# A change to a kernel

A Trainium2 kernel in raw Bass. Each change is traced through the code before it is run; then its result is given, and at the end why.

## The inputs

From the reference program:

~~~python
D_MODEL = 2048
BATCH = 1
SEQ = 256
DEPTH = 1
DEC_BATCH = 1
DEC_SEQ = 256
PAST_LEN = 128
HEAD_DIM = 128
NA_HEADS = 8
GQA_Q_HEADS = 8
GQA_KV_HEADS = 2
GRID_W = 64
NA_ROWS_MAX = 8
NA_COLS = 16
NA_QCOL_BLOCK = 16
NA_KCOL_BLOCK = NA_QCOL_BLOCK + NA_COLS
Q_BLOCK = 128
ROPE_THETA = 10000.0
PLE_DIM = 256
D_FF = -(-8 * D_MODEL // (3 * 256)) * 256
RMS_EPS = 1e-6
NEG_INF = -1e30
NA_WIDTH = NA_HEADS * HEAD_DIM
GQA_Q_WIDTH = GQA_Q_HEADS * HEAD_DIM
GQA_KV_WIDTH = GQA_KV_HEADS * HEAD_DIM
IN_COLS = 3 * NA_WIDTH + GQA_Q_WIDTH + 2 * GQA_KV_WIDTH + 2 * D_MODEL
kernel_name = "hybrid_natten_gqa_sandwich_encoder"
_drawn_inputs = setup_inputs
def setup_inputs(seed: int = 0) -> dict:
    key = jax.random.key(seed)
    ks = jax.random.split(key, 24)
    f32 = jnp.float32
    def w(k, shape, fan_in):
        return jax.random.normal(k, shape, f32) * fan_in ** -0.5
    def gain(k, shape):
        return 1.0 + 0.1 * jax.random.normal(k, shape, f32)
    return {
        "x_prompt": jax.random.normal(ks[0], (BATCH, SEQ, D_MODEL), f32),
        "x_sample": jax.random.normal(ks[1], (DEC_BATCH, DEC_SEQ, D_MODEL), f32),
        "p_prompt": jax.random.normal(ks[2], (DEPTH, BATCH, SEQ, PLE_DIM), f32),
        "p_sample": jax.random.normal(ks[3], (DEPTH, DEC_BATCH, DEC_SEQ, PLE_DIM), f32),
        "g_pre_mix": gain(ks[4], (DEPTH, D_MODEL)),
        "w_in": w(ks[5], (DEPTH, D_MODEL, IN_COLS), D_MODEL),
        "rpb": 0.1 * jax.random.normal(ks[6], (DEPTH, NA_HEADS, 2 * NA_ROWS_MAX - 1, 2 * NA_COLS - 1), f32),
        "g_q": gain(ks[7], (DEPTH, HEAD_DIM)),
        "g_k": gain(ks[8], (DEPTH, HEAD_DIM)),
        "w_branch_a": w(ks[9], (DEPTH, NA_WIDTH, D_MODEL), NA_WIDTH),
        "w_branch_b": w(ks[10], (DEPTH, GQA_Q_WIDTH, D_MODEL), GQA_Q_WIDTH),
        "w_out": w(ks[11], (DEPTH, D_MODEL, D_MODEL), D_MODEL),
        "g_post_mix": gain(ks[12], (DEPTH, D_MODEL)),
        "g_pre_ffn": gain(ks[13], (DEPTH, D_MODEL)),
        "w_ffn_in": w(ks[14], (DEPTH, D_MODEL, 2 * D_FF), D_MODEL),
        "w_ffn_out": w(ks[15], (DEPTH, D_FF, D_MODEL), D_FF),
        "g_post_ffn": gain(ks[16], (DEPTH, D_MODEL)),
        "w_ple": w(ks[17], (DEPTH, PLE_DIM, D_MODEL), PLE_DIM),
        "w_ple_gate": w(ks[18], (DEPTH, D_MODEL, D_MODEL), D_MODEL),
        "g_ple": gain(ks[19], (DEPTH, D_MODEL)),
    }
def setup_inputs(seed=0):
    import zlib
    import numpy as np
    out = dict(_drawn_inputs(seed))
    spreads = {}
    factors = {}
    for name, (base, spread) in spreads.items():
        noise = np.random.default_rng([zlib.crc32(name.encode()), seed]).standard_normal(out[name].shape)
        drawn = base * np.exp(spread * noise) if base else spread * noise
        out[name] = __import__('jax').numpy.asarray(drawn.astype(out[name].dtype))
    for name, factor in factors.items():
        out[name] = (out[name] * factor).astype(out[name].dtype)
    return out
~~~

## The kernel

This version passes the check below. Parts that the changes do not touch are left out, as marked.

~~~python
from contextlib import ExitStack
import numpy as np
import concourse.bass as bass
from concourse import mybir
F32 = mybir.dt.float32
F32R = mybir.dt.float32r
ALU = mybir.AluOpType
ACT = mybir.ActivationFunctionType
AX_X = mybir.AxisListType.X
P = 128
T = 512
GROUPS = 2
S = T // GROUPS
TT = T // P
# ... lines 15 to 23 left out
DF = 5632
FT = DF // P
CH = 4
# ... lines 27 to 31 left out
HALF = 8
# ... lines 33 to 44 left out
N_EMBED_A = N_OUT + KT
N_FFN = N_EMBED_A + 1
# ... lines 47 to 59 left out
FB = D // T
WIDE_BANKS = (4, 0, 4, 0)
IN_BANKS = (6, 7, 2, 3, 4, 5, 0, 1)
# ... lines 63 to 85 left out
    half = DH // 2
# ... lines 87 to 108 left out
def build(nc, xT, x_tok, pT, gains, gain_rows, gains_qk, w_in, rpb, w_branch_a, w_branch_b, w_out, w_ffn_in, w_ffn_out,
          w_ple, w_ple_gate, rope_cos, rope_sin, rope_rot, flip, col_mask, ident, y):
    ctx = ExitStack()
    with ctx:
# ... lines 113 to 115 left out
        R_O = R_Q + 64 * KB
        R_W = R_O + 32 * KB
# ... lines 118 to 164 left out
        resid = at("resid", R_O, [P, TT, FB, T])
# ... lines 166 to 173 left out
        gain_in = at("gain_in", R_Q + 24 * KB, [P, FB, T])
# ... lines 175 to 192 left out
        w_raw = at("w_raw", R_W, [P, 2, HALF, P])
# ... lines 194 to 196 left out
        w_four = (tuple(at(name, R_O + off * KB, [P, HALF, P])[:] for name, off in (
# ... lines 198 to 226 left out
        resid_dram = nc.dram_tensor("resid_dram", [P, TT, FB, T], F32, kind="Internal")
        pad_dram = nc.dram_tensor("pad_dram", [HEADS * (2 * NA_ROWS_MAX - 1), PADC], F32, kind="Internal")
        def sem(name):
            return ctx.enter_context(nc.semaphore(name))
# ... lines 231 to 235 left out
        raw_landed = [sem("raw_landed0"), sem("raw_landed1")]
        hi_ready = sem("hi_ready")
        lo_ready = sem("lo_ready")
# ... lines 239 to 319 left out
        four_landed = [[sem(f"{name}_landed{par}") for name in ("a11", "a12", "a21", "a22")] for par in range(2)]
# ... lines 321 to 324 left out
        nat_gained = sem("nat_gained")
        nat_d = sem("nat_d")
# ... lines 327 to 335 left out
        h_ready = sem("h_ready")
        turned_h = sem("turned_h")
        resid_hi_ready = sem("resid_hi_ready")
        resid_lo_ready = sem("resid_lo_ready")
        h_squared = sem("h_squared")
        embed_half = sem("embed_half")
# ... lines 342 to 348 stand in the diff
        hid_landed = [sem(f"hid_landed{i}") for i in range(6)]
        out_read = sem("out_read")
        ffn_read = sem("ffn_read")
# ... lines 352 to 358 left out
        y_ready = sem("y_ready")
        y_stored = sem("y_stored")
        w_in_v = w_in.rearrange("(k p) n -> p k n", p=P)
# ... lines 362 to 368 stand in the diff
        x_v = xT.rearrange("(k p) t -> p k t", p=P)
        p_v = pT.rearrange("(k p) t -> p k t", p=P)
        x_tok_v = x_tok.rearrange("(t p) (f c) -> p t f c", p=P, c=T)
# ... lines 372 to 374 left out
        def _(sp):
            def fetch(n, half, src, shape=None):
                sp.wait_ge(lo_ready, 2 * n + half + 1)
                dst = w_raw[:, half] if shape is None else w_raw[:, half].rearrange("p s c -> p (s c)").rearrange(
                    "p (k c) -> p k c", k=shape)
                sp.dma_start(dst, src).then_inc(raw_landed[half], 16)
            def fetch_tall(n, view, col):
                for half in range(2):
                    fetch(n, half, view[:, half * HALF:(half + 1) * HALF, bass.ds(col, P)])
            for i, (first, end) in enumerate(X_PARTS):
                sp.dma_start(x_f[:, first:end], x_v[:, first:end]).then_inc(x_landed[i], 16)
                if i == 0:
                    fetch_tall(0, w_in_v, C_KB)
# ... lines 388 to 393 left out
            for j in range(KV):
                n0 = j * GROUP_UNITS
                if j:
                    fetch_tall(n0, w_in_v, C_KB + j * DH)
                fetch_tall(n0 + 1, w_in_v, C_VB + j * DH)
                with sp.Fori(1, PER_KV + 1) as r:
                    n = r * HEAD_UNITS + (n0 + 2 - HEAD_UNITS)
                    h = j * PER_KV - 1
                    fetch_tall(n, w_in_v, r * DH + (C_QB + h * DH))
                    fetch_tall(n + 1, w_in_v, r * DH + (C_KA + h * DH))
                    fetch_tall(n + 2, w_in_v, r * DH + (C_QA + h * DH))
                    fetch_tall(n + 3, w_in_v, r * DH + (C_VA + h * DH))
                    for i in range(2):
                        fetch_tall(n + 4 + i, w_in_v, r * 2 * P + (C_GA + (2 * h + i) * P))
                    for i in range(2):
                        fetch_tall(n + 6 + i, w_in_v, r * 2 * P + (C_GB + (2 * h + i) * P))
# ... lines 410 to 418 left out
            with sp.Fori(1, KT // 2) as i:
                for slot in range(2):
                    n = i * 2 + (N_BRANCH + slot)
                    fetch(n, 0, wa_v[:, :, bass.ds(i * 2 * P + slot * P, P)])
                    fetch(n, 1, wb_v[:, :, bass.ds(i * 2 * P + slot * P, P)])
                    sp.wait_ge(unit_read, n)
                    sp.dma_start(gate_in[:, slot], gate_dram.ap()[bass.ds(i * 2 + slot, 1)].rearrange(
# ... lines 426 to 430 left out
            def spread_gain(i, dst):
                sp.dma_start(dst[:].rearrange("p f c -> p (f c)"), gain_rows[i:i + 1].to_broadcast([P, D])).then_inc(
                    gain_landed[i], 16)
# ... lines 434 to 436 left out
            spread_gain(MIX, gain_post)
            sp.dma_start(p_f[:], p_v).then_inc(p_landed, 16)
            for i in range(2, FB * 4):
                fetch_wide(N_OUT + i, wo_v, i % 4, i // 4)
                if i in (4, 6, 8, 10):
                    t = (i - 4) // 2
                    sp.dma_start(resid[:, t], x_tok_v[:, t]).then_inc(resid_landed, 16)
# ... lines 444 to 453 stand in the diff
                    k = k0 + 4 * kq + 2 * half
                    fetch(N_FO + j, half, wf_v[:, k:k + 2, fb * T:(fb + 1) * T], 2)
            def fetch_hidden(c, first, end):
                k0 = FO_CHUNKS[c][0]
                for g in range(first, end):
                    last = k0 + 4 * g + 3
                    for slot in range(2):
                        sp.wait_ge(hid_stored[slot], 16 * ((last - slot) // 2 + 1))
                    dst = (hid_c, hid_d)[c % 2][:, 4 * g:4 * g + 4].bitcast(F32)
# ... lines 463 to 472 stand in the diff
                    if free is None:
                        sp.wait_ge(lo_ready, p * PRODUCTS + (H_SEVEN + 3 + last_op - 2 * PRODUCTS))
                    else:
                        free(kind)
# ... lines 477 to 487 stand in the diff
                sp.wait_ge(nat_d, 4)
                if kind == 3:
                    sp.wait_ge(lo_ready, H_SEVEN + 2)
                if kind == 1:
# ... lines 492 to 504 left out
            for j in range(FT):
# ... lines 506 to 517 left out
                    fetch_hidden(2, j - 14, j - 13)
                if j == 26:
                    sp.wait_ge(unit_done, plain(N_FO + 24))
                if 26 <= j < 28:
# ... lines 522 to 528 stand in the diff
                    sp.dma_start(p_f[:], p_v).then_inc(p_landed, 16)
                    spread_gain(FFN, gain_ffn)
            fetch_embed(N_EMBED_B, 8)
            for kq in range(2):
                fetch_wide(N_PLE + kq, wg_v, kq, 0)
            sp.wait_ge(unit_done, plain(N_EMBED_B) + 1)
            spread_gain(PLE_N, gain_ple)
            sp.wait_ge(embed_stored, 32)
            sp.wait_ge(h_ready, TT * FB + 2 * TT)
# ... lines 538 to 547 left out
        def _(pool):
# ... lines 549 to 554 left out
            for k in range(X_SQ_BY_ACT):
# ... lines 556 to 558 left out
                nc.gpsimd.tensor_tensor(x_sq[:, k], x_f[:, k], x_f[:, k], ALU.mult).then_inc(x_sq_p, 1)
# ... lines 560 to 573 left out
        def _(act):
            def split_hi(n, par, half, free=True):
                act.wait_ge(raw_landed[half], 16 * plain(n) + 16)
                nc.scalar.copy(w_hi[:, 2 * par + half], w_raw[:, half]).then_inc(hi_ready, 1)
# ... lines 578 to 608 left out
            for h in range(HEADS):
                for rl in range(2):
                    first = (h * rows + NA_ROWS_MAX - 1 - 2 - rl) * PADC
                    act.dma_start(bias_flipped[rl * GRID:(rl + 1) * GRID, h],
                                  bass.AP(pad_dram, first, [[1, GRID], [PADC, E_ROWS], [1, GRID]])).then_inc(
# ... lines 614 to 627 left out
            def exps(ready, value, src, which, scale, done):
                act.wait_ge(ready, value)
                for t in range(TT):
                    ins = nc.scalar.activation(probs[:, t], src[:, t], ACT.Exp, bias=neg_top[:, which, t:t + 1],
                                               scale=scale, accum_out=psum_p[:, which, t:t + 1])
                    ins.then_inc(done, 1)
# ... lines 634 to 729 left out
            def square_h(t):
                act.wait_ge(h_ready, TT * FB)
                if t:
                    act.wait_ge(h_squared, t)
                nc.scalar.activation(sums[:, 0].rearrange("p f c -> p (f c)"),
                                     resid[:, t].rearrange("p f c -> p (f c)"), ACT.Square,
                                     accum_out=ssq_h[:, t:t + 1]).then_inc(h_squared, 1)
            act.wait_ge(gained, TT * FB)
            embed_first(0)
            for k in range(KT):
                high(0, k, TURN_A_BANKS)
                if k == 1:
                    act.wait_ge(unit_done, N_EMBED_A + 1)
                    embed_tile(0, 1, 0)
                if k in (1, 2, 3):
# ... lines 745 to 754 stand in the diff
            next_hi(N_FFN, N_FFN % 2)
            square_h(3)
            act.wait_ge(embed_read, 2 * TT)
            for f in range(2):
                act.dma_start(embed_dram.ap()[f], embed[:, f]).then_inc(embed_stored, 16)
            def store_hidden(f, slot):
                act.wait_ge(hid_lo_ready, f + 1)
                dst = hid_dram.ap()[f:f + 1] if isinstance(f, int) else hid_dram.ap()[bass.ds(f, 1)]
                act.dma_start(dst.rearrange("k p a t -> p (k a t)"),
                              hid_st[:, slot].rearrange("p a t -> p (a t)").bitcast(F32)).then_inc(hid_stored[slot], 16)
            def d_high(w):
# ... lines 766 to 769 left out
                if w == 6:
                    act.wait_ge(nat_gained, 4)
                dst = act_hi[:, 2 * g:2 * g + 2, S:] if o == 3 else (d1, t2, d2)[o][:, 2 * g:2 * g + 2, 0]
                nc.scalar.copy(dst, bank[:, D_BANKS[w]].rearrange("p (k t) -> p k t", k=2)).then_inc(d_hi_ready, 1)
            def product_high(p, q, j):
                par, (n_sum, kind) = q % 2, PRODUCT_FROM[j]
                if n_sum:
                    act.wait_ge(w_summed, p * 4 + n_sum)
                else:
                    act.wait_ge(four_landed[par][kind], p * 8 + (16 - 8 * par))
                src = w_sum if kind is None else w_four[par][kind]
                nc.scalar.copy(w_hi[:, (H_SEVEN + PRODUCTS * q + j) % 4], src).then_inc(hi_ready, 1)
            for i in range(CH):
                n = N_FFN + 2 * i
                par = n % 2
                if 0 < i < CH - 1:
                    next_hi(n, par)
                elif i:
# ... lines 788 to 797 left out
                if i:
                    store_hidden(i - 1, (i - 1) % 2)
                    act.wait_ge(unit_done, n + 2)
                    if i < CH - 1:
# ... lines 802 to 890 left out
        def _(dve):
            def split_lo(n, par, half):
                dve.wait_ge(hi_ready, 2 * n + half + 1)
                nc.vector.tensor_tensor(w_lo[:, 2 * par + half], w_raw[:, half],
                                        w_hi[:, 2 * par + half].bitcast(F32), ALU.subtract).then_inc(lo_ready, 1)
# ... lines 896 to 902 left out
            def diagonal(q, first=False):
# ... lines 904 to 906 left out
                nc.vector.tensor_tensor(diag[:], ident_t[:].unsqueeze(1).to_broadcast([P, TT, P]),
                                        rs[:].unsqueeze(2).to_broadcast([P, TT, P]), ALU.mult).then_inc(norm_diag, 1)
            def evacuate(n, par, dst):
                dve.wait_ge(unit_done, n + 1)
                nc.vector.tensor_tensor(dst, bank[:, par], rstd[:], ALU.mult).then_inc(unit_read, 1)
            nc.vector.memset(top[:], 0.0).then_inc(lo_ready, 1)
            nc.vector.memset(neg_top[:], 0.0).then_inc(lo_ready, 1)
            nc.vector.memset(inv_p[:], 0.0).then_inc(unit_read, 1)
            dve.wait_ge(gains_landed, 32)
            def x_lo(k):
                dve.wait_ge(x_hi_ready, k + 1)
                nc.vector.scalar_tensor_tensor(act_lo[:, k], x_f[:, k], g_t[:, G_PRE, k:k + 1],
                                               act_hi[:, k].bitcast(F32), ALU.mult, ALU.subtract).then_inc(x_lo_ready, 1)
# ... lines 920 to 955 left out
            def low_part(e, g):
                dve.wait_ge(qk_hi_ready, e + 1)
                nc.vector.scalar_tensor_tensor(qk_lo[:], qk_raw[:], gqk_t[:, g:g + 1], qk_hi[:].bitcast(F32),
                                               ALU.mult, ALU.subtract).then_inc(qk_lo_ready, 1)
            def na_low(value, hi, lo):
                dve.wait_ge(na_hi_ready, value)
                nc.vector.tensor_tensor(lo[:], qkv_f[:], hi[:].bitcast(F32), ALU.subtract).then_inc(na_lo_ready, 1)
            def rope(e, q, g, hi, lo):
                mean_square(q, DH, B_NORM)
                dve.wait_ge(qk_rotated, e + 1)
                nc.vector.tensor_tensor(rope_s[:], bank[:, B_MISC], sin_t[:], ALU.mult).then_inc(rope_s_ready, 1)
                diagonal(q)
                nc.vector.scalar_tensor_tensor(rope_c[:], qk_raw[:], gqk_t[:, g:g + 1], cos_t[:],
                                               ALU.mult, ALU.mult).then_inc(rope_c_ready, 1)
# ... lines 970 to 973 left out
                nc.vector.tensor_tensor(rope_c[:], rope_c[:], bank[:, B_NORM], ALU.mult).then_inc(rope_done, 1)
                dve.wait_ge(rope_hi_ready, e + 1)
                nc.vector.tensor_tensor(lo[:], rope_c[:], hi[:].bitcast(F32), ALU.subtract).then_inc(rope_lo_ready, 1)
            def low_of_bank(hi_sem, value, lo, hi, b, done):
                dve.wait_ge(hi_sem, value)
                nc.vector.tensor_tensor(lo.rearrange("p a b -> p (a b)"), bank[:, b],
                                        hi.bitcast(F32).rearrange("p a b -> p (a b)"), ALU.subtract).then_inc(done, 1)
# ... lines 981 to 983 left out
            def normalise(exp_sem, value, which, inv_sem, done):
# ... lines 985 to 987 left out
                for t in range(TT):
                    nc.vector.tensor_scalar(probs[:, t], probs[:, t], inv_p[:, which, t:t + 1], None,
                                            ALU.mult).then_inc(done, 1)
            def head_low(k):
                dve.wait_ge(head_hi_ready, k + 1)
                nc.vector.tensor_tensor(head_lo[:, k], head_f[:, k], head_hi[:, k].bitcast(F32),
                                        ALU.subtract).then_inc(head_lo_ready, 1)
            scores = bank[:, B_SCORE:B_SCORE + 2].rearrange("p g (q s) -> p (g q) s", q=2)
            def head(j, r, last):
# ... lines 997 to 1013 left out
                nc.vector.tensor_scalar(neg_top[:, 0], top[:, 0], -SCALE, None, ALU.mult).then_inc(neg_top_b, 1)
# ... lines 1015 to 1020 left out
                for g in range(GROUPS):
                    for qi in range(2):
                        nc.vector.scalar_tensor_tensor(
# ... lines 1024 to 1027 left out
                            ALU.mult, ALU.add).then_inc(biased_a, 1)
# ... lines 1029 to 1031 left out
                nc.vector.tensor_scalar(neg_top[:, 1], top[:, 1], -1.0, None, ALU.mult).then_inc(neg_top_a, 1)
# ... lines 1033 to 1038 left out
                nc.vector.tensor_copy(head_f[:, bass.ds(hd + HEADS, 1)], bank[:, B_MISC:B_MISC + 1]).then_inc(head_b_read, 1)
# ... lines 1040 to 1046 left out
                nc.vector.tensor_copy(head_f[:, bass.ds(hd, 1)], bank[:, B_MISC:B_MISC + 1]).then_inc(head_a_read, 1)
# ... lines 1048 to 1078 left out
            with dve.Fori(0, KT // 2) as i:
                for slot in range(2):
# ... lines 1081 to 1085 left out
                    nc.vector.tensor_tensor(mix_b[:], bank[:, 2 * slot + 1], gate_in[:, slot, 1], ALU.mult).then_inc(unit_read, 1)
# ... lines 1087 to 1090 left out
                    nc.vector.tensor_tensor(act_lo[:, bass.ds(m, 1)], mix_a[:].rearrange("p (a t) -> p a t", a=1),
                                            act_hi[:, bass.ds(m, 1)].bitcast(F32), ALU.subtract).then_inc(mix_lo_ready, 1)
                    dve.wait_ge(mix_lo_ready, m + 1)
            def gain(src, which, t, fb, by):
                dst = sums if which == MIX else sums_b
                nc.vector.tensor_tensor(dst[:, t, fb], src, by[:, fb], ALU.mult).then_inc(gained, 1)
# ... lines 1097 to 1100 left out
            for fb in range(FB):
                for kq in range(4):
                    n = N_OUT + 4 * fb + kq
                    if kq == 3 and fb == FB - 1:
                        dve.wait_ge(p_hi_ready, 1)
                        nc.vector.tensor_tensor(p_lo[:], p_f[:], p_hi[:].bitcast(F32), ALU.subtract).then_inc(p_lo_ready, 1)
# ... lines 1107 to 1116 left out
            def token_var(which, t0, t1, squares, count):
# ... lines 1118 to 1120 left out
                if which == FFN:
                    dve.wait_ge(eps_ready, 1)
                    nc.vector.scalar_tensor_tensor(var_t[:, which, t0:t1], ssq_t[:, which, t0:t1], 1.0 / D,
                                                   eps_h[:, t0:t1], ALU.mult, ALU.add).then_inc(nat_var, 1)
                else:
                    nc.vector.tensor_scalar(var_t[:, which, t0:t1], ssq_t[:, which, t0:t1], 1.0 / D, EPS, ALU.mult,
                                            ALU.add).then_inc(nat_var, 1)
            def add_resid(which, t, fb, done):
                r, s = (resid, sums) if which == MIX else (resid_b, sums_b)
                nc.vector.scalar_tensor_tensor(r[:, t, fb], s[:, t, fb], rs_t[:, which, t:t + 1],
                                               r[:, t, fb], ALU.mult, ALU.add).then_inc(done, 1)
            def low(which, k, banks):
                dve.wait_ge(resid_hi_ready, which * KT + k + 1)
                src = bank[:, banks[k % len(banks)]]
                if which == 0:
                    nc.vector.scalar_tensor_tensor(act_lo[:, k], src, g_t[:, G_FFN, k:k + 1],
                                                   act_hi[:, k].bitcast(F32), ALU.mult,
                                                   ALU.subtract).then_inc(resid_lo_ready, 1)
                else:
                    nc.vector.tensor_tensor(act_lo[:, k], src, act_hi[:, k].bitcast(F32),
                                            ALU.subtract).then_inc(resid_lo_ready, 1)
            def residual(which, banks, splits):
# ... lines 1143 to 1146 left out
                for i in range(early):
                    add_resid(which, i % TT, i // TT, h_ready)
                for k in range(KT):
                    low(which, k, banks)
                    i = early + k
                    if i < FB * TT:
                        add_resid(which, i % TT, i // TT, h_ready)
# ... lines 1154 to 1159 left out
            dve.wait_ge(resid_landed, 16 * TT)
            next_lo(N_EMBED_A - 1, (N_EMBED_A - 1) % 2)
            residual(0, TURN_A_BANKS, {3: (N_EMBED_A + 2, 0), 6: (N_EMBED_A + 2, 1)})
# ... lines 1163 to 1181 stand in the diff
                src = w_sum if kind is None else w_four[par][kind]
                slot = (H_SEVEN + PRODUCTS * q + j) % 4
                dve.wait_ge(hi_ready, p * PRODUCTS + (H_SEVEN + j + 1))
                nc.vector.tensor_tensor(w_lo[:, slot], src, w_hi[:, slot].bitcast(F32), ALU.subtract).then_inc(lo_ready, 1)
            def weight_sum(p, q, i):
                par = q % 2
                a11, a12, a21, a22 = w_four[par]
                landed = p * 8 + (16 - 8 * par)
                low_before = p * PRODUCTS + (H_SEVEN + 3)
                if i == 1:
                    dve.wait_ge(lo_ready, low_before - 2)
                    dve.wait_ge(four_landed[par][2], landed)
                    dve.wait_ge(four_landed[par][3], landed)
                    dst, x, y = w_sum, a21, a22
                elif i == 2:
                    dve.wait_ge(four_landed[par][0], landed)
                    dst, x, y = a21, a21, a11
                elif i == 3:
                    dve.wait_ge(lo_ready, low_before)
                    dve.wait_ge(w_summed, p * 4 + 2)
                    dst, x, y = a11, w_sum, a11
                else:
                    dve.wait_ge(lo_ready, low_before + 1)
                    dve.wait_ge(w_summed, p * 4 + 3)
# ... lines 1206 to 1226 stand in the diff
                if o == 3:
                    lo, hi = act_lo[:, 2 * g:2 * g + 2, S:], act_hi[:, 2 * g:2 * g + 2, S:]
                else:
                    lo, hi = ((d1, t2, d2)[o][:, 2 * g:2 * g + 2, part] for part in (1, 0))
                nc.vector.tensor_tensor(lo, bank[:, D_BANKS[w]].rearrange("p (k t) -> p k t", k=2),
                                        hi.bitcast(F32), ALU.subtract).then_inc(d_lo_ready, 1)
            for i in range(CH):
                n = N_FFN + 2 * i
# ... lines 1235 to 1238 left out
                nc.vector.tensor_tensor(silu[:], bank[:, IN_BANKS[2 * i]], rstd[:], ALU.mult).then_inc(ffn_read, 1)
                if 0 < i < CH - 1:
                    next_lo(n, par)
                if i == 1:
                    d_low(0)
                    gain_quarter(1, 1, 3)
                    d_low(1)
                    nat_sum(1, 3)
                    d_low(2)
                    nat_sum(2, 3)
# ... lines 1249 to 1252 left out
                if i == CH - 1:
# ... lines 1254 to 1262 left out
                nc.vector.tensor_tensor(hid_f[:], silu[:], bank[:, IN_BANKS[2 * i + 1]], ALU.mult).then_inc(hid_ready, 1)
                if 0 < i < CH - 1:
# ... lines 1265 to 1268 left out
                if i == CH - 1:
                    product_low(0, 0, 2)
                    dve.wait_ge(hid_hi_ready, i + 1)
                if i == 0:
# ... lines 1273 to 1281 stand in the diff
                    d_low(5)
                    nat_sum(3, 4)
                    d_low(6)
                    d_low(7)
                elif i == 2:
                    split_lo(n + 3, 1 - par, 1)
                if i == CH - 1:
                    product_low(0, 0, 3)
                    weight_sum(0, 0, 4)
            def seven(p0, first=False, last=False):
                for q in range(4):
                    p = p0 + q
                    f = p0 + (CH + q)
# ... lines 1295 to 1300 left out
                    for j in range(PRODUCTS):
# ... lines 1302 to 1315 left out
                        if j == 5:
# ... lines 1317 to 1319 left out
                            nc.vector.tensor_tensor(gu[:].rearrange("p a t -> p (a t)"), gu[:].rearrange(
                                "p a t -> p (a t)"), rstd[:], ALU.mult).then_inc(ffn_read, 1)
                        if j == 6:
# ... lines 1323 to 1325 left out
                            nc.vector.scalar_tensor_tensor(gu[:], up[:], -1.0, gu[:], ALU.mult,
                                                           ALU.mult).then_inc(hid_ready, 1)
# ... lines 1328 to 1334 left out
                        if j == 1 and not (first and q == 0):
                            dve.wait_ge(hid_hi_ready, f)
                            nc.vector.tensor_tensor(hid_st[:, (q + 1) % 2, 1], gu[:].rearrange("p a t -> p (a t)"),
                                                    hid_st[:, (q + 1) % 2, 0].bitcast(F32),
                                                    ALU.subtract).then_inc(hid_lo_ready, 1)
# ... lines 1340 to 1345 left out
            dve.wait_ge(hid_hi_ready, FT)
            nc.vector.tensor_tensor(hid_st[:, 1, 1], gu[:].rearrange("p a t -> p (a t)"),
                                    hid_st[:, 1, 0].bitcast(F32), ALU.subtract).then_inc(hid_lo_ready, 1)
# ... lines 1349 to 1356 left out
            for j, (c, _, kn, fb, kq) in enumerate(OUT_LIST):
# ... lines 1358 to 1386 left out
                if j == 38:
                    dve.wait_ge(p_hi_ready, 2)
                    nc.vector.tensor_tensor(p_lo[:], p_f[:], p_hi[:].bitcast(F32), ALU.subtract).then_inc(p_lo_ready, 1)
# ... lines 1390 to 1396 left out
            def gate_block(fb, t):
# ... lines 1398 to 1403 left out
                nc.vector.tensor_tensor(gated[:, t % 2], sig[:, t % 2], e, ALU.mult).then_inc(gated_ready, 1)
# ... lines 1405 to 1426 left out
        def _(pe):
            def unit(n, par, terms, fillers=0, gate=None, hooks=None, free=True,
                     half_sem=None):
                if free:
                    pe.wait_ge(unit_read, n - fillers)
                for idx, (b, hi, lo, start, stop) in enumerate(terms):
                    half, sub = divmod(idx, HALF)
                    slot = 2 * par + half
                    if hooks and idx in hooks:
                        hooks[idx]()
                    if sub == 0:
                        pe.wait_ge(lo_ready, 2 * n + (half + 3))
                    if gate:
                        gate(idx)
                    nc.tensor.matmul(bank[:, b], w_hi[:, slot, sub], hi, start=start, stop=False)
                    nc.tensor.matmul(bank[:, b], w_hi[:, slot, sub], lo, start=False, stop=False)
                    last = nc.tensor.matmul(bank[:, b], w_lo[:, slot, sub], hi, start=False, stop=stop)
                    if half_sem is not None and idx == HALF - 1:
                        last.then_inc(half_sem, 1)
                last.then_inc(unit_done, 1)
            def tall(b):
                return [(b, act_hi[:, k], act_lo[:, k], k == 0, k == KT - 1) for k in range(KT)]
# ... lines 1449 to 1544 left out
            for j in range(KV):
                n0 = j * GROUP_UNITS
                e0 = j * (PER_KV + 1)
                if j == 0:
                    unit(0, 0, tall(0), gate=lambda k: pe.wait_ge(x_lo_ready, k + 1), free=False)
# ... lines 1550 to 1587 left out
            def wide_unit(n, base, kq, gate=None, before=None, free=None):
                par = n % 2
                if kq < 3 or gate:
                    for i in range(4):
# ... lines 1592 to 1594 left out
                        if i % 2 == 0:
                            pe.wait_ge(lo_ready, 2 * n + i // 2 + 3)
# ... lines 1597 to 1607 left out
                else:
                    pe.wait_ge(lo_ready, 2 * n + 4)
# ... lines 1610 to 1623 left out
            def embed_unit(n, halves, turns):
                for half, (base, free) in enumerate(halves):
                    pe.wait_ge(lo_ready, 2 * n + half + 3)
# ... lines 1627 to 1634 left out
            def turn(which, k, banks, embedded):
                pe.wait_ge(h_ready, TT * FB * which + TT * (k // 4) + TT)
# ... lines 1637 to 1640 left out
                for t in range(TT):
                    last = nc.tensor.transpose(bank[:, banks[k % len(banks)], t * P:(t + 1) * P],
                                               (resid, resid_b)[which][:, t, k // 4, (k % 4) * P:(k % 4 + 1) * P], ident_t[:])
# ... lines 1644 to 1649 left out
            def pair(n, banks):
                turned = 2
                for k in range(KT + LAG):
# ... lines 1653 to 1655 left out
                    for u, idx in ((0, k), (1, k - LAG)):
                        if not 0 <= idx < KT:
                            continue
                        half, sub = divmod(idx, HALF)
                        slot = 2 * ((n + u) % 2) + half
                        b = banks[u]
                        if sub == 0:
                            pe.wait_ge(lo_ready, 2 * (n + u) + half + 3)
# ... lines 1664 to 1671 left out
            pair(N_FFN, IN_BANKS)
            def turn_d(w):
                o, g = divmod(w, 4)
                th, kh = ((0, 0), (1, 1), (1, 0), (0, 1))[o]
                pe.wait_ge(nat_d, (1, 3, 2, 4)[o])
# ... lines 1677 to 1680 left out
                for kk in range(2):
                    k = 2 * g + kk
                    for tt in range(2):
                        col = kk * S + tt * P
                        last = nc.tensor.transpose(bank[:, D_BANKS[w], col:col + P],
                                                   resid[:, 2 * th + tt, 2 * kh + k // 4, (k % 4) * P:(k % 4 + 1) * P],
                                                   ident_t[:])
                last.then_inc(turned_d, 1)
            def turning(first, at):
# ... lines 1690 to 1696 stand in the diff
            unit(N_FFN + 6, (N_FFN + 6) % 2, tall(IN_BANKS[6]), free=False)
            unit(N_FFN + 7, (N_FFN + 7) % 2, tall(IN_BANKS[7]), free=False)
            def moving(j, k):
# ... lines 1700 to 1702 left out
                kk, ts = {0: (k, slice(0, S)), 3: (HALF + k, slice(0, S)), 5: (HALF + k, slice(S, T)),
                          6: (k, slice(S, T))}[j]
                return act_hi[:, kk, ts], act_lo[:, kk, ts]
            def seven(p0, first=False):
                for q in range(4):
                    p = p0 + q
                    for j in range(PRODUCTS):
                        if first and q == 0:
                            if 0 < j < 5:
                                turn_d(11 + j)
                            if j == 0:
                                pe.wait_ge(ffn_read, CH)
                            if j == 1:
                                pe.wait_ge(hid_ready, CH)
# ... lines 1717 to 1720 left out
                        pe.wait_ge(lo_ready, p * PRODUCTS + (H_SEVEN + j + 3))
                        slot = (H_SEVEN + PRODUCTS * q + j) % 4
                        out = bank[:, j, 0:S]
                        for k in range(HALF):
# ... lines 1725 to 1727 left out
                            last = nc.tensor.matmul(out, w_lo[:, slot, k], hi, start=False, stop=k == HALF - 1)
# ... lines 1729 to 1733 left out
            for j, (c, k0, kn, fb, kq) in enumerate(OUT_LIST):
# ... lines 1735 to 1739 left out
                if kq == 0:
                    if b < 2:
                        pe.wait_ge(combined, PAIRS * PRODUCTS - 2 * (1 - b))
                    elif b - 2 < (len(FO_CHUNKS) - 1) * FB:
# ... lines 1744 to 1752 left out
                if j == FT - 1:
                    pe.wait_ge(lo_ready, 2 * n + 4)
# ... lines 1755 to 1759 left out
                for i in range(4):
                    if i % 2 == 0:
                        pe.wait_ge(lo_ready, 2 * n + i // 2 + 3)
# ... lines 1763 to 1772 left out
            for fb in range(FB):
                if fb > 1:
                    pe.wait_ge(sig_ready, TT * (fb - 1))
                for kq in range(4):
                    if fb:
                        wide_unit(N_PLE + 4 * fb + kq, WIDE_BANKS[fb], kq)
                    else:
                        wide_unit(N_PLE + kq, WIDE_BANKS[0], kq, before=turn_ahead,
                                  gate=lambda k: pe.wait_ge(resid_lo_ready, KT + k + 1),
                                  free=lambda t: pe.wait_ge(embed_read, 3 * TT + t + 1))
def kernel(x_prompt, x_sample, p_prompt, p_sample, g_pre_mix, w_in, rpb, g_q, g_k, w_branch_a, w_branch_b,
           w_out, g_post_mix, g_pre_ffn, w_ffn_in, w_ffn_out, g_post_ffn, w_ple, w_ple_gate, g_ple):
    import concourse.bacc as bacc
# ... lines 1786 to 1791 stand in the diff
        "xT": lay(np.concatenate([np.asarray(x_prompt)[0], np.asarray(x_sample)[0]]).T),
        "x_tok": lay(np.concatenate([np.asarray(x_prompt)[0], np.asarray(x_sample)[0]])),
        "pT": lay(np.concatenate([np.asarray(p_prompt)[0, 0], np.asarray(p_sample)[0, 0]]).T),
        "gains": lay(np.stack([column(g) for g in (g_pre_mix, g_post_mix, g_pre_ffn, g_post_ffn, g_ple)], axis=1)),
        "gain_rows": lay(np.stack([np.asarray(g)[0] for g in (g_post_mix, g_post_ffn, g_ple, g_pre_ffn)])),
        "gains_qk": lay(np.stack([np.asarray(g_q)[0], np.asarray(g_k)[0]], axis=1)),
        "w_in": lay(np.asarray(w_in)[0]),
        "rpb": lay(np.asarray(rpb)[0].reshape(-1, 2 * NA_COLS - 1)),
# ... lines 1800 to 1806 stand in the diff
    }
    feeds.update(shape_constants())
    nc = bacc.Bacc("TRN2", target_bir_lowering=False, num_devices=1)
    aps = {name: nc.dram_tensor(name, a.shape, mybir.dt.from_np(a.dtype), kind="ExternalInput").ap()
           for name, a in feeds.items()}
    aps["y"] = nc.dram_tensor("y", (T, D), F32, kind="ExternalOutput").ap()
    build(nc, **aps)
    y = run_bass_kernel_spmd(nc, [feeds], core_ids=[0]).results[0]["y"]
    return lay(y[:S])[None], lay(y[S:])[None]
~~~

## The check

Each version is built for the chip and then run in the instruction-level simulator with its race detector on. The run must end, and the outputs must be finite and agree with the reference within bounds. A version can fail by a data race, a semaphore race, a deadlock, NaN or inf, wrong values, a read of memory that it has not written, or a refusal by the build. The simulator fills memory that was never written with NaN and refuses most reads of bytes that still belong to an earlier tile. The race detector takes semaphore waits and drains, with what follows from them, as order. Queue order serves between TensorE's matmuls and transposes, except in the row-tile case below; on another engine it does not order a compute instruction's write after an earlier compute instruction's read, whatever the distance. It also counts as data races, when nothing orders them, two engines on one PSUM bank and 32-partition quadrant, reads included; two matmuls from different row tiles of one tiling mode into one bank and quadrant; and two Pool instructions in which different Q7 cores both read or both write the same 16 partitions, the cores being counted from each operand's start partition. A wait on an engine's compute instruction covers its earlier compute instructions. Most reads of SBUF or PSUM bytes last written under another tensor's name are refused, padding included.

## Change 1, to the kernel above

~~~diff
--- before.py
+++ after.py
@@ -342,7 +342,7 @@
         embed_read = sem("embed_read")
         embed_stored = sem("embed_stored")
         embed_landed = sem("embed_landed")
-        resid_stored = sem("resid_stored")
+        resid_stored = [sem("resid_stored0"), sem("resid_stored1")]
         resid_back = sem("resid_back")
         eps_ready = sem("eps_ready")
         hid_stored = [sem("hid_stored0"), sem("hid_stored1")]
@@ -362,7 +362,6 @@
         wa_v = w_branch_a.rearrange("(k p) n -> p k n", p=P)
         wb_v = w_branch_b.rearrange("(k p) n -> p k n", p=P)
         wo_v = w_out.rearrange("(k p) n -> p k n", p=P)
-        wi_v = w_ffn_in.rearrange("(k p) n -> p k n", p=P)
         wf_v = w_ffn_out.rearrange("(k p) n -> p k n", p=P)
         wp_v = w_ple.rearrange("(k p) n -> p k n", p=P)
         wg_v = w_ple_gate.rearrange("(k p) n -> p k n", p=P)
@@ -444,10 +443,6 @@
             def fetch_embed(n, first):
                 for half in range(2):
                     fetch(n, half, wp_v[:, :, (first + 4 * half) * P:(first + 4 * half + 4) * P], 2)
-            def fetch_in(n, f):
-                for i in range(CH):
-                    fetch_tall(n + 2 * i, wi_v, f * P + i * P)
-                    fetch_tall(n + 2 * i + 1, wi_v, f * P + (DF + i * P))
             def fetch_out(j):
                 _, k0, _, fb, kq = OUT_LIST[j]
                 for half in range(2):
@@ -463,10 +458,11 @@
                     sp.dma_start(dst, hid_dram.ap()[k0 + 4 * g:k0 + 4 * g + 4].rearrange("k p a t -> p k a t")).then_inc(
                         hid_landed[3 * (c % 2) + g], 16)
             def fetch_four(p, q, kind, view_half, col):
-                sp.dma_start(w_four[q % 2][kind], wi_v[:, view_half * HALF:(view_half + 1) * HALF, bass.ds(
-                    col, P)]).then_inc(four_landed[q % 2][kind], 16)
+                sp.dma_start(w_four[q % 2][kind].rearrange("p k c -> p (k c)"),
+                             w_ffn_in[bass.ds(col, 1), view_half].rearrange("a p c -> p (a c)")).then_inc(
+                                 four_landed[q % 2][kind], 16)
             def fetch_pair(p, q, free):
-                g_col, u_col = p * P + CH * P, p * P + (DF + CH * P)
+                g_col, u_col = p + CH, p + (FT + CH)
                 order = (0, 2, 3, 1) if q == 1 and free else (0, 2, 1, 3)
                 for kind in order:
                     half, col, last_op = kind % 2, (g_col, g_col, u_col, u_col)[kind], (5, 5, 4, 6)[kind]
@@ -477,11 +473,15 @@
                     fetch_four(p, q, kind, half, col)
             fetch_embed(N_EMBED_A, 0)
             for i in range(CH):
-                fetch_tall(N_FFN + 2 * i, wi_v, i * P)
-                fetch_tall(N_FFN + 2 * i + 1, wi_v, DF + i * P)
-                if i == 0:
-                    sp.wait_ge(h_ready, TT * FB)
-                    spread_gain(3, gain_in)
+                for u in range(2):
+                    for half in range(2):
+                        n = N_FFN + 2 * i + u
+                        sp.wait_ge(lo_ready, 2 * n + half + 1)
+                        sp.dma_start(w_raw[:, half].rearrange("p k c -> p (k c)"),
+                                     w_ffn_in[i + u * FT, half]).then_inc(raw_landed[half], 16)
+                    if i == 1 and u == 0:
+                        sp.wait_ge(h_ready, TT * FB)
+                        spread_gain(3, gain_in)
             def free_first(kind):
                 sp.wait_ge(turned_d, 12)
             def free_second(kind):
@@ -522,7 +522,8 @@
                     fetch_hidden(3, j - 26, j - 25)
                 if j == 38:
                     sp.wait_ge(unit_done, plain(N_FO + 36))
-                    sp.wait_ge(resid_stored, 16 * TT)
+                    for half in range(2):
+                        sp.wait_ge(resid_stored[half], 16)
                     for t in range(TT):
                         sp.dma_start(resid_b[:, t], resid_dram.ap()[:, t]).then_inc(resid_back, 16)
                 if j == 36:
@@ -745,10 +746,11 @@
                     embed_tile(0, 1, k)
                 if k in (2, 5):
                     split_hi(N_EMBED_A + 2, N_EMBED_A % 2, k // 5)
-                if k == 10:
+                if k in (10, 12):
                     act.wait_ge(h_ready, TT * FB)
-                    for t in range(TT):
-                        act.dma_start(resid_dram.ap()[:, t], resid[:, t]).then_inc(resid_stored, 16)
+                    half = k // 12
+                    act.dma_start(resid_dram.ap()[:, 2 * half:2 * half + 2], resid[:, 2 * half:2 * half + 2]).then_inc(
+                        resid_stored[half], 16)
                 if k in (12, 15):
                     square_h(k // 15)
             square_h(2)
@@ -1163,19 +1165,37 @@
             def quarter(th, kh):
                 return resid[:, 2 * th:2 * th + 2, 2 * kh:2 * kh + 2].rearrange("p t f c -> p t (f c)")
             def gain_quarter(th, kh, count):
-                dve.wait_ge(resid_stored, 16 * TT)
+                dve.wait_ge(resid_stored[th], 16)
+                dve.wait_ge(h_squared, 2 * th + 2)
                 dve.wait_ge(gain_landed[3], 16)
                 dve.wait_ge(turned_h, KT)
                 row = gain_in[:, 2 * kh:2 * kh + 2].rearrange("p f c -> p (f c)").unsqueeze(1).to_broadcast([P, 2, 2 * T])
                 nc.vector.tensor_tensor(quarter(th, kh), quarter(th, kh), row, ALU.mult).then_inc(nat_gained, 1)
+            def nat_sum(i, gained_count):
+                dve.wait_ge(nat_gained, gained_count)
+                if i:
+                    dve.wait_ge(nat_d, i)
+                if i == 0:
+                    ins = nc.vector.tensor_tensor(quarter(0, 0), quarter(0, 0), quarter(1, 0), ALU.subtract)
+                elif i == 1:
+                    ins = nc.vector.tensor_tensor(quarter(1, 0), quarter(1, 1), quarter(1, 0), ALU.subtract)
+                elif i == 2:
+                    ins = nc.vector.scalar_tensor_tensor(quarter(1, 1), quarter(1, 1), -1.0, quarter(0, 0), ALU.mult,
+                                                         ALU.subtract)
+                else:
+                    ins = nc.vector.scalar_tensor_tensor(quarter(0, 1), quarter(1, 1), -1.0, quarter(0, 1), ALU.mult,
+                                                         ALU.subtract)
+                ins.then_inc(nat_d, 1)
+            gain_quarter(0, 0, 1)
             next_lo(N_FFN, N_FFN % 2)
             dve.wait_ge(h_squared, TT)
             nc.vector.tensor_scalar(var[:], ssq_h[:], 1.0 / D, EPS, ALU.mult, ALU.add).then_inc(norm_var, 1)
             dve.wait_ge(norm_var, NORM_FFN_IN + 1)
             nc.vector.tensor_scalar(eps_h[:], var[:], EPS, None, ALU.mult).then_inc(eps_ready, 1)
             diagonal(NORM_FFN_IN)
+            gain_quarter(1, 0, 2)
+            nat_sum(0, 2)
             next_lo(N_FFN + 1, (N_FFN + 1) % 2)
-            gain_quarter(0, 0, 1)
             keep_rstd(NORM_FFN_IN, B_H_NORM, 2)
             def product_low(p, q, j):
                 par, (_, kind) = q % 2, PRODUCT_FROM[j]
@@ -1206,21 +1226,6 @@
                     dve.wait_ge(four_landed[par][1], landed)
                     dst, x, y = w_sum, a11, a12
                 nc.vector.tensor_tensor(dst, x, y, ALU.add).then_inc(w_summed, 1)
-            def nat_sum(i, gained_count):
-                dve.wait_ge(nat_gained, gained_count)
-                if i:
-                    dve.wait_ge(nat_d, i)
-                if i == 0:
-                    ins = nc.vector.tensor_tensor(quarter(0, 0), quarter(0, 0), quarter(1, 0), ALU.subtract)
-                elif i == 1:
-                    ins = nc.vector.tensor_tensor(quarter(1, 0), quarter(1, 1), quarter(1, 0), ALU.subtract)
-                elif i == 2:
-                    ins = nc.vector.scalar_tensor_tensor(quarter(1, 1), quarter(1, 1), -1.0, quarter(0, 0), ALU.mult,
-                                                         ALU.subtract)
-                else:
-                    ins = nc.vector.scalar_tensor_tensor(quarter(0, 1), quarter(1, 1), -1.0, quarter(0, 1), ALU.mult,
-                                                         ALU.subtract)
-                ins.then_inc(nat_d, 1)
             def d_low(w):
                 o, g = divmod(w, 4)
                 dve.wait_ge(d_hi_ready, w + 1)
@@ -1273,9 +1278,6 @@
                     dve.wait_ge(hid_hi_ready, i + 1)
                 nc.vector.tensor_tensor(hid_st[:, i % 2, 1], hid_f[:], hid_st[:, i % 2, 0].bitcast(F32),
                                         ALU.subtract).then_inc(hid_lo_ready, 1)
-                if i == 0:
-                    gain_quarter(1, 0, 2)
-                    nat_sum(0, 2)
                 if i == 1:
                     gain_quarter(0, 1, 4)
                     split_lo(n + 3, 1 - par, 1)
@@ -1690,7 +1692,7 @@
                 return {idx: (lambda w=first + i: turn_d(w)) for i, idx in enumerate(at)}
             unit(N_FFN + 2, (N_FFN + 2) % 2, tall(IN_BANKS[2]), free=False,
                  hooks={HALF: lambda: spread(NORM_FFN_IN, B_H_NORM)})
-            unit(N_FFN + 3, (N_FFN + 3) % 2, tall(IN_BANKS[3]), free=False, hooks=turning(0, (6, 9, 12, 15)))
+            unit(N_FFN + 3, (N_FFN + 3) % 2, tall(IN_BANKS[3]), free=False, hooks=turning(0, (5, 8, 11, 14)))
             unit(N_FFN + 4, (N_FFN + 4) % 2, tall(IN_BANKS[4]), free=False, hooks=turning(4, (5, 8, 11, 14)))
             pe.wait_ge(rstd_ready, 2)
             unit(N_FFN + 5, (N_FFN + 5) % 2, tall(IN_BANKS[5]), free=False, hooks=turning(8, (3, 6, 9, 12)))
@@ -1786,6 +1788,8 @@
     from concourse.bass_utils import run_bass_kernel_spmd
     def lay(a):
         return np.ascontiguousarray(a)
+    def tall_tiles(w):
+        return lay(w.reshape(2, HALF, P, -1, P).transpose(3, 0, 2, 1, 4).reshape(-1, 2, P, HALF * P))
     def column(g):
         return np.asarray(g)[0].reshape(KT, P).T
     feeds = {
@@ -1800,7 +1804,7 @@
         "w_branch_a": lay(np.asarray(w_branch_a)[0]),
         "w_branch_b": lay(np.asarray(w_branch_b)[0]),
         "w_out": lay(np.asarray(w_out)[0]),
-        "w_ffn_in": lay(np.asarray(w_ffn_in)[0]),
+        "w_ffn_in": tall_tiles(np.asarray(w_ffn_in)[0]),
         "w_ffn_out": lay(np.asarray(w_ffn_out)[0]),
         "w_ple": lay(np.asarray(w_ple)[0]),
         "w_ple_gate": lay(np.asarray(w_ple_gate)[0]),
~~~

### Trace

1. Hunks in the diff's order.
 - `resid_stored` becomes two semaphores.
 - `wi_v` and `fetch_in` go.
 - `fetch_four` and `fetch_pair` index `w_ffn_in` by tile number.
 - The SP start of the feed-forward fetches reads `w_ffn_in[i + u * FT, half]`, and `spread_gain(3, gain_in)` moves behind unit N_FFN+2.
 - The j == 38 wait takes both semaphores.
 - ACT stores `resid` in two halves, at k = 10 and k = 12.
 - DVE: `gain_quarter` waits per half and on `h_squared`; `nat_sum` is defined earlier; `gain_quarter(0, 0, 1)` precedes `next_lo(N_FFN...)`; `gain_quarter(1, 0, 2)` and `nat_sum(0, 2)` precede `next_lo(N_FFN + 1...)`.
 - PE: `turning(0, (5, 8, 11, 14))`.
 - Host: `tall_tiles` reorders the weight.

2. Layout. The source is [2048, 11264]. `reshape(2, HALF, P, -1, P)` gives row = half*1024 + k*128 + p and column = tile*128 + c, with 88 tiles. `transpose(3, 0, 2, 1, 4)` gives [tile, half, p, k, c], reshaped to [88, 2, 128, 1024]. The old gate column i*128 is tile i. The old up column 5632 + i*128 is tile 44 + i = `i + u * FT`. The destination `w_raw[:, half]` flattened is (k c), 1024 elements per partition. For i=0, u=0: tile 0. For i=3, u=1: tile 47. These agree with the old values.

3. `fetch_pair`: old `p*P + CH*P` is tile p+4; old `p*P + DF + CH*P` is tile p+48 = `p + (FT + CH)`. For p = 0 the tiles are 4 and 48; for the last p = 39 they are 43 and 87, the last of 88. `half = kind % 2` chooses rows as before. The source `w_ffn_in[bass.ds(col, 1), view_half]` is [1, 128, 1024]; `"a p c -> p (a c)"` merges a size-1 axis, the same shape of operation as `"k p a t -> p (k a t)"` on a one-row `hid_dram` slice. The offset reaches 87*262144*4 bytes, about 91 MB, inside the tensor and a 32-bit register. The destination views of the second parity are left out; the first are whole [P, HALF, P] tensors, which flatten.

4. The two stores. `half = k // 12` is 0 at k=10 and 1 at k=12. Each moves tiles 2h and 2h+1 after `act.wait_ge(h_ready, TT * FB)`, and adds 16 to its own semaphore. A wait for 16 on a semaphore with a single DMA means all the data landed, as the Trainium skill's DMA page states for the full increment. The reload into `resid_b` waits on both. No partial count can satisfy a wait.

5. Does the later `spread_gain(3, gain_in)` form a cycle with the earlier `gain_quarter(0, 0, 1)`? SP must first pass the fetches of n = N_FFN+2, which wait `lo_ready` 2n+1 and 2n+2, that is, the lows of N_FFN+1. Who makes those? The body of `next_lo` is left out, but `split_lo(n + 3, 1 - par, 1)` beside `next_lo(n, par)` in the i loop makes `next_lo(n, par)` serve unit n+2. Then `next_lo(N_EMBED_A - 1, ...)` is N_FFN, the `residual(0, ...)` splits (N_EMBED_A + 2) are N_FFN+1, and `next_lo(N_FFN, ...)` is N_FFN+2. ACT agrees: `split_hi(N_EMBED_A + 2, ...)` at k = 2 and 5. So the lows of N_FFN+1 are done inside `residual`, before the gain. SP gets through, waits `h_ready` 16 (also given in `residual`), and issues the gain. Only N_FFN+3 must wait for the lows of N_FFN+2, and its fetch follows the spread. No cycle.

6. Other waits of the first gain: `resid_stored[0]` comes from k=10; `h_squared` 2 from `square_h(0)` and `square_h(1)` at k = 12 and 15; `turned_h` 16 from the PE pair. That pair needs the lows of N_FFN and N_FFN+1 and the activation lows, all from `residual` and the `next_lo(N_EMBED_A - 1, ...)` before it. Nothing there waits for DVE past this point. The second gain needs `h_squared` 4; ACT runs `next_hi(N_FFN)` before `square_h(3)`, which needs the fetched N_FFN+2 and the finished unit N_FFN, both reachable. The same wait 4 already stood on DVE at `dve.wait_ge(h_squared, TT)`.

7. In-place writes to `resid`. Gain (0,0) writes tiles 0 and 1, columns of f 0 and 1. Readers of those: the store (resid_stored[0]), the squares 0 and 1 (h_squared 2), the transposes (turned_h 16). Squares 2, 3 and the second store read other tiles. DVE's own `add_resid` is covered through h_ready into the ACT store. Gain (1,0) waits `resid_stored[1]` and h_squared 4. All readers are ordered.

8. Counts. `nat_gained` goes 1 (0,0), 2 (1,0), 3 (1,1), 4 (0,1). `nat_sum(0, 2)` waits 2 and gives `nat_d` 1; `nat_sum(1, 3)` waits 3 and nat_d 1, so its write of quarter (1,0) follows the read by sum 0. Sum 2 reads quarter (0,0) after nat_d 2. The algebra is unchanged. The helper is defined before its first call.

9. `w_four`, but for one tile, lies on R_O, over `resid`. SP waits `turned_d` 12 before loading the first pair and `nat_d` 4 before the second, and these cover gains of both halves and thus both stores and all squares. `gain_in` is written later than before and still after h_ready 16; its last readers are the unmoved gains (1,1) and (0,1).

10. What did the old `nat_d` 1 also order? It followed `keep_rstd(NORM_FFN_IN, B_H_NORM, 2)` and the reads of banks 6 and 7 at i=0. Now it precedes them, so `turn_d(0)` may write `D_BANKS[0]` before these reads. A bank shared with B_H_NORM, 6 or 7 would collide unless another wait guards it. `pe.wait_ge(rstd_ready, 2)` stands before unit N_FFN+5 on bank 5, which suggests B_H_NORM is bank 5. The values of D_BANKS and the guards after `pe.wait_ge(nat_d, ...)` are left out. Banks used by the pair's turns are still covered: DVE's `low` and ACT's `high` precede sum 0. No printed line shows a collision.

11. PE hooks one index earlier: 5, 8, 11, 14. At 8 the hook runs before the half-1 `lo_ready` wait; the turn needs nat_d 1, given before `next_lo(N_FFN + 1...)`. So neither waits on the other. Turns 0 to 3 keep their order. ACT's `d_high` and DVE's `d_low` keep their places.

12. Weighing: layout, semaphores and progress close. The riskiest new access is the PE transpose of `turn_d(0)`, whose SBUF source closes by `pe.wait_ge(nat_d, (1, 3, 2, 4)[o])`; its PSUM bank rests on lines left out. The riskiest fully visible one is gain (0,0), closed by the three waits of step 7. The forecast is a pass, with a PSUM race as the residual risk.

Verdict before the run: it passes the check (chance of passing: 78 in 100).

### Result

The version passed the check. It also gave the right result on a Trainium2 chip.

## Why change 1 passed

A near version failed with a data race:

~~~text
RaceCondition: Single-core race (core 0)
WRITE(resid_93) without proper synchronization with prior op READ(resid_93) which is Activation instruction #525, but this WRITE is only synchronized with Activation instructions through #524.
Prior Instruction I-2054 : ACT Activation wait:S[h_squared]>=1 out=[dt.float32@sums_111_set:[[8192, 128], [1, 2048]], dt.float32@ssq_h_150_set+1:[[4, 128], [1, 1]]] in=[dt.float32@resid_93_set+2048:[[8192, 128], [1, 2048]], 0, 1, 0] func=ActivationFunctionType.Square  update:S[h_squared]++1
[cut]
~~~

From that version to this one:

~~~diff
--- before.py
+++ after.py
@@ -1167,4 +1167,5 @@
             def gain_quarter(th, kh, count):
                 dve.wait_ge(resid_stored[th], 16)
+                dve.wait_ge(h_squared, 2 * th + 2)
                 dve.wait_ge(gain_landed[3], 16)
                 dve.wait_ge(turned_h, KT)
~~~

The weakest place is the in-place multiply of `gain_quarter(0, 0, 1)`, now ahead of `dve.wait_ge(h_squared, TT)`. It overwrites `resid` tiles 0 and 1, which ACT still reads in `square_h(0)` and `square_h(1)`, at k = 12 and k = 15. `resid_stored[0]` comes from a store issued at k = 10, before both squares, and `turned_h`, whose increments are not printed, appears from its name to count the PE turns; the message shows that no wait of the near version covers `square_h(1)`. `dve.wait_ge(h_squared, 2 * th + 2)` does: 2 for th = 0, 4 for th = 1.

The near version lacks only that line. Its message names a read by Activation #525 of `resid_93_set+2048`, with output `ssq_h_150_set+1` and wait `S[h_squared]>=1`: this is `square_h(1)`. The write was synchronized with Activation only through #524. The writer is not named; likely it is `gain_quarter(0, 0, 1)`. In the kernel before the change, that call stood after `dve.wait_ge(h_squared, TT)`, which protected both squares.

The deciding rule is in the check and the message: a write must be ordered after an earlier read on another engine by waits that cover the read. The tile layout also holds: the gate is tile `i`, the up half `i + u * FT`. The chip run, reported separately, was right as well.

The trace in hindsight. The forecast was right. Step 7 decided it: the gain on tiles 0 and 1 is ordered after "the squares 0 and 1 (h_squared 2)", the very protection whose removal fails in the near version. Step 6 placed those squares at k = 12 and 15 and found no cycle. Step 5 rested on the unprinted body of `next_lo`, inferred from its neighbours. Step 10 rested on unprinted bank values and guards, and guessed the bank of `B_H_NORM`. The pass settles its open doubt for the simulator: no PSUM collision was reported. It does not confirm the guessed bank number.

To carry over. When an in-place write is moved ahead of a wait, list every engine that still reads those bytes and check that a remaining wait covers the last read; a store's semaphore does not cover reads that the same engine issues after the store.
